# A change to a kernel

A Trainium2 kernel in Tile. Each change is traced through the code before it is run; then its result is given, and at the end why.

## The inputs

From the reference program:

~~~python
D_MODEL = 1024
BATCH = 1
SEQ = 512
DEPTH = 1
HEAD_DIM = 64
DIFF_HEADS = 4
DIFF_QK = 2 * HEAD_DIM
DIFF_V = 2 * HEAD_DIM
DIFF_WIDTH = DIFF_HEADS * DIFF_V
SWA_Q_HEADS = 8
SWA_KV_HEADS = 2
SWA_GROUP = SWA_Q_HEADS // SWA_KV_HEADS
SWA_WIDTH = SWA_Q_HEADS * HEAD_DIM
WINDOW = 128
BLOCK = 128
MIX_WIDTH = DIFF_WIDTH + SWA_WIDTH
N_ATT_HEADS = SWA_Q_HEADS + DIFF_HEADS
COL_DQ = DIFF_HEADS * DIFF_QK
COL_DK = DIFF_HEADS * DIFF_QK
COL_DV = DIFF_HEADS * DIFF_V
COL_SQ = SWA_Q_HEADS * HEAD_DIM
COL_SK = SWA_KV_HEADS * HEAD_DIM
COL_SV = SWA_KV_HEADS * HEAD_DIM
IN_WIDTH = COL_DQ + COL_DK + COL_DV + COL_SQ + COL_SK + COL_SV
SPLITS = (COL_DQ, COL_DQ + COL_DK, COL_DQ + COL_DK + COL_DV, COL_DQ + COL_DK + COL_DV + COL_SQ, COL_DQ + COL_DK + COL_DV + COL_SQ + COL_SK)
PEER_HEADS = 8
N_KEYS = 128
N_EXPERTS = N_KEYS * N_KEYS
PEER_QUERY = 256
PEER_HALF = PEER_QUERY // 2
PEER_TOPK = 16
PEER_CHUNK = 128
LN_EPS = 1e-5
DEEPNORM_ALPHA = (2 * DEPTH) ** 0.25
def setup_inputs(seed: int = 0) -> dict:
    key = jax.random.key(seed)
    ks = jax.random.split(key, 20)
    f32 = jnp.float32
    def nrm(k, shape, s):
        return jax.random.normal(k, shape, f32) * s
    col = jnp.arange(IN_WIDTH)
    is_v = ((col >= SPLITS[1]) & (col < SPLITS[2])) | (col >= SPLITS[4])
    col_scale = jnp.where(is_v, DEEPNORM_BETA, 1.0).astype(f32)
    L, D = DEPTH, D_MODEL
    return {
        "x": nrm(ks[0], (BATCH, SEQ, D), 1.0),
        "c": nrm(ks[1], (BATCH, D), 1.0),
        "w_ada": nrm(ks[2], (L, D, 6 * D), D ** -0.5),
        "b_ada": nrm(ks[3], (L, 6 * D), 0.01),
        "w_in": nrm(ks[4], (L, D, IN_WIDTH), D ** -0.5) * col_scale,
        "lambda_q1": nrm(ks[5], (L, HEAD_DIM), 0.1),
        "lambda_k1": nrm(ks[6], (L, HEAD_DIM), 0.1),
        "lambda_q2": nrm(ks[7], (L, HEAD_DIM), 0.1),
        "lambda_k2": nrm(ks[8], (L, HEAD_DIM), 0.1),
        "subln_g": 1.0 + nrm(ks[9], (L, DIFF_V), 0.02),
        "sinks": nrm(ks[10], (L, SWA_Q_HEADS), 0.5),
        "w_out": nrm(ks[11], (L, MIX_WIDTH, D), MIX_WIDTH ** -0.5 * DEEPNORM_BETA),
        "ln1_g": 1.0 + nrm(ks[12], (L, D), 0.02),
        "ln1_b": nrm(ks[13], (L, D), 0.02),
        "w_pq": nrm(ks[14], (L, D, PEER_HEADS * PEER_QUERY), D ** -0.5),
        "sub_keys": nrm(ks[15], (L, PEER_HEADS, 2, N_KEYS, PEER_HALF), PEER_HALF ** -0.5),
        "u_tab": nrm(ks[16], (L, N_EXPERTS, D), D ** -0.5 * DEEPNORM_BETA),
        "v_tab": nrm(ks[17], (L, N_EXPERTS, D), DEEPNORM_BETA),
        "ln2_g": 1.0 + nrm(ks[18], (L, D), 0.02),
        "ln2_b": nrm(ks[19], (L, D), 0.02),
    }
def setup_inputs(seed=0):
    import zlib
    import numpy as np
    out = dict(_drawn_inputs(seed))
    spreads = {}
    factors = {'b_ada': 4.283,
     'lambda_q1': 8.0,
     'lambda_k1': 3.389,
     'lambda_q2': 4.881,
     'lambda_k2': 6.329,
     'subln_g': 7.271,
     'sinks': 5.878,
     'ln2_g': 2.909,
     'ln2_b': 2.842}
    for name, (base, spread) in spreads.items():
        noise = np.random.default_rng([zlib.crc32(name.encode()), seed]).standard_normal(out[name].shape)
        drawn = base * np.exp(spread * noise) if base else spread * noise
        out[name] = __import__('jax').numpy.asarray(drawn.astype(out[name].dtype))
    for name, factor in factors.items():
        out[name] = (out[name] * factor).astype(out[name].dtype)
    return out
~~~

## The kernel

This version passes the check below. Parts that the changes do not touch are left out, as marked.

~~~python
import math
from contextlib import ExitStack
import numpy as np
import concourse.bass as bass
import concourse.tile as tile
from concourse import mybir
from concourse.masks import make_identity
from concourse._compat import with_exitstack
F32 = mybir.dt.float32
F32R = mybir.dt.float32r
BF = mybir.dt.bfloat16
I32 = mybir.dt.int32
U32 = mybir.dt.uint32
AF = mybir.ActivationFunctionType
OP = mybir.AluOpType
AX = mybir.AxisListType
P = 128
D = 1024
S = 512
NT = S // P
KB = D // P
H = 8
K16 = 16
# ... lines 24 to 40 stand in the diff
    dma = nc.sync.dma_start
    dbg = dbg or {}
    const = ctx.enter_context(tc.tile_pool(name="const", bufs=1))
    stream = ctx.enter_context(tc.tile_pool(name="stream", bufs=1))
    hpool = ctx.enter_context(tc.tile_pool(name="hpool", bufs=1))
    dram = ctx.enter_context(tc.tile_pool(name="dram", bufs=1, space=bass.MemoryType.DRAM))
    ident = const.tile([P, P], F32, name="ident")
    make_identity(nc, ident)
    iota = const.tile([P, P], F32, name="iota")
    mhalf = const.tile([P, 1], F32, name="mhalf")
    nc.vector.memset(mhalf, -0.5)
    modc = const.tile([P, 48], F32, name="modc")
    bada = const.tile([P, 48], F32, name="bada")
# ... lines 54 to 61 stand in the diff
            tc.add_manual_dep(ins.ins, pace[0].ins.name,
                              mybir.DependencyInfo(mybir.DependencyClass.NoSync, mybir.DependencyReason.DATA),
                              reason="spread over the blocks")
    def split(src, shape, eng_hi=None):
        hi = stream.tile(shape, F32R, name="hi", tag="hi", bufs=3)
        lo = stream.tile(shape, F32R, name="lo", tag="lo", bufs=3)
        nc.scalar.copy(hi, src)
        split.last = nc.vector.tensor_sub(lo, src, hi.bitcast(F32))
        return hi, lo
    def load_raw(src, shape):
        raw = stream.tile(shape, F32, name="raw", tag="raw", bufs=3)
        dma(raw, src)
        return raw
    def mm3(ps, lh, ll, rh, rl, first, last):
# ... lines 76 to 96 stand in the diff
    psA = pro.enter_context(tc.tile_pool(name="psA", bufs=8, space=bass.MemoryType.PSUM))
    def bank(shape=None):
        t = psA.tile([P, 512], F32, name="bank", tag="bank", bufs=8)
        return t
    def row_of(pool, cols, name):
        row = pool.tile([P, D], F32, name=name, tag=name)
        for g in range(2):
            ps = bank()
            for i in range(4):
                k = g * 4 + i
                nc.tensor.matmul(ps[:, i * P:(i + 1) * P], cols[:, k:k + 1].to_broadcast([P, P]), ident,
                                 start=True, stop=True)
            nc.scalar.copy(row[:, g * 512:(g + 1) * 512], ps)
        return row
    at_stack = ExitStack()
    mixp = at_stack.enter_context(tc.tile_pool(name="mixp", bufs=1, reuse_waits="tile"))
    mh = mixp.tile([P, KB, S], F32R, name="mh")
    ml = mixp.tile([P, KB, S], F32R, name="ml")
    gp_stack = ExitStack()
    at = gp_stack.enter_context(tc.tile_pool(name="at", bufs=1, reuse_waits="tile"))
    pg = gp_stack.enter_context(tc.tile_pool(name="pg", bufs=1, reuse_waits="tile"))
    csil = pg.tile([P, D], F32, name="csil")
    dma(csil, A["c"].partition_broadcast(P))
    nc.scalar.activation(csil, csil, AF.Silu)
    dma(bada, A["b_ada"])
    scale1 = const.tile([P, KB], F32, name="scale1")
    scale2 = const.tile([P, KB], F32, name="scale2")
    def gemv(which, b):
        n = which * KB + b
        c1 = slice(n, n + 1)
        w = pg.tile([P, D], F32, name="wada", tag="wada", bufs=3)
        dma(w, A["w_adaT"][n])
        junk = pg.tile([P, D], F32, name="junk", tag="junk", bufs=1)
        paced(nc.vector.scalar_tensor_tensor(junk, w, 1.0, csil, op0=OP.mult, op1=OP.mult, accum_out=modc[:, c1]))
        if which in (1, 4):
            sc = scale1 if which == 1 else scale2
            nc.vector.tensor_scalar(sc[:, b:b + 1], modc[:, c1], bada[:, c1], 1.0, op0=OP.add, op1=OP.add)
        else:
            nc.vector.tensor_add(modc[:, c1], modc[:, c1], bada[:, c1])
    def rest_mod():
        for w in (2, 4, 3, 5):
            for b in range(KB):
                gemv(w, b)
                yield
    def cols(which):
        return modc[:, which * KB:(which + 1) * KB]
    def drain(g, n=None):
        i = 0
        while n is None or i < n:
            try:
                next(g)
            except StopIteration:
                return False
            i += 1
        return True
    rest = rest_mod()
    dvn = at.tile([P, NT, 640], F32, name="dvn")
    def proj_T(src, pool, name, tag, bufs):
        hi, lo = split(load_raw(src, [P, KB, P]), [P, KB, P])
        ps = bank()
        for k in range(KB):
            mm3(ps, hi[:, k, :], lo[:, k, :], hh[:, k, :], hl[:, k, :], k == 0, k == KB - 1)
            if k % 2:
                yield
        t = pool.tile([P, S], F32, name=name, tag=tag, bufs=bufs)
        nc.scalar.copy(t, ps)
        return t
    pe_order = ExitStack()
    pe_order.enter_context(tc.manual_schedule(engines={mybir.EngineType.PE}))
    pv = [bank() for _ in range(NT)]
    pt4 = [bank() for _ in range(4)]
    for c in range(4):
        for j in range(2):
# ... lines 170 to 173 left out
            dma(xt, A["xT"][:, k, :])
            if j == 0:
                dv_hl = split(load_raw(A["w_dv"][c], [P, 2, 512]), [P, 2, 512])
                t4_hl = split(load_raw(A["w_k4"][c], [P, 2, 512]), [P, 2, 512])
            nc.vector.tensor_scalar(xt, xt, scale1[:, k:k + 1], modc[:, k:k + 1], op0=OP.mult, op1=OP.add)
            nc.scalar.copy(hh[:, k, :], xt)
            nc.vector.tensor_sub(hl[:, k, :], xt, hh[:, k, :].bitcast(F32))
            for t in range(NT):
# ... lines 182 to 187 left out
    for t in range(4):
        q = at.tile([P, S], F32, name="qk", tag="qk", bufs=6)
        nc.scalar.copy(q, pt4[t])
        qk4.append(q)
    for t in range(NT):
        nc.scalar.copy(dvn[:, t, 0:512], pv[t])
    dma(iota, A["iota"].partition_broadcast(P))
    subg = at.tile([P, P], F32, name="subg")
    dma(subg, A["subln_g"].partition_broadcast(P))
    nc.vector.tensor_scalar_mul(subg, subg, 1.0 - LAM0)
    sink = at.tile([P, 8], F32, name="sink")
    dma(sink, A["sinks"].partition_broadcast(P))
    lv = at.tile([P, 4, 64], F32, name="lv")
    dma(lv, A["lam"].partition_broadcast(P))
    lj = at.tile([P, 64], F32, name="lj")
    ls = at.tile([P, 2], F32, name="ls")
    for i in range(2):
        nc.vector.scalar_tensor_tensor(lj, lv[:, 2 * i, :], 1.0, lv[:, 2 * i + 1, :], op0=OP.mult, op1=OP.mult,
                                       accum_out=ls[:, i:i + 1])
    nc.scalar.activation(ls, ls, AF.Exp)
    nlam = at.tile([P, 1], F32, name="nlam")
    nc.vector.scalar_tensor_tensor(nlam, ls[:, 1:2], -LAM0, ls[:, 0:1], op0=OP.add, op1=OP.subtract)
    def to_mix_T(k, m):
        ps = bank()
        for t in range(NT):
            nc.tensor.transpose(ps[:, t * P:(t + 1) * P], m[:, t, :], ident)
        nc.scalar.copy(mh[:, k, :], ps)
# ... lines 215 to 217 left out
    def diff_a(h, dq, dk):
        bias = at.tile([P, S], F32, name="dbias", tag="dbias", bufs=2)
        dma(bias, A["dbias"][h])
        mx, nmx, z, rz = (small(n, [P, 8]) for n in ("mx", "nmx", "z", "rz"))
        cc = small("cc", [P, NT])
        av = at.tile([P, 10, P], F32, name="a", tag="a", bufs=2)
        for qb in (3, 2, 1, 0):
# ... lines 225 to 227 left out
            for m in range(2):
# ... lines 229 to 233 left out
                pace[0] = nc.vector.tensor_tensor_reduce(s[:, :nk], ps[:, :nk], bias[:, (3 - qb) * P:], op0=OP.add, op1=OP.max,
                                               scale=0.125, scalar=LOWEST, accum_out=mx[:, j:j + 1])
                sm.append(s)
            fill()
            nc.vector.tensor_scalar_mul(nmx[:, hs], mx[:, hs], -1.0)
            for m in range(2):
                j = 2 * qb + m
                nc.scalar.activation(sm[m][:, :nk], sm[m][:, :nk], AF.Exp, bias=nmx[:, j:j + 1],
                                     accum_out=z[:, j:j + 1])
            nc.vector.reciprocal(rz[:, hs], z[:, hs])
            nc.vector.scalar_tensor_tensor(cc[:, qb:qb + 1], z[:, 2 * qb:2 * qb + 1], rz[:, 2 * qb + 1:2 * qb + 2],
                                           nlam, op0=OP.mult, op1=OP.mult)
            o0 = qb * (qb + 1) // 2
            a = av[:, o0:o0 + qb + 1, :].rearrange("p k c -> p (k c)")
            nc.vector.scalar_tensor_tensor(a, sm[1][:, :nk], cc[:, qb:qb + 1], sm[0][:, :nk],
                                           op0=OP.mult, op1=OP.add)
# ... lines 250 to 254 left out
    def diff_b(h, st):
        av, rz = st
        pend = None
        ss = small("ss", [P, NT])
        o = at.tile([P, NT, P], F32, name="o", tag="o", bufs=2)
        po = bank()
        for qb in (3, 2, 1, 0):
# ... lines 262 to 264 left out
            for kb in range(qb + 1):
                nc.tensor.transpose(pt[:, kb * P:(kb + 1) * P], av[:, o0 + kb, :], ident)
            aT = at.tile([P, S], F32, name="aT", tag="aT", bufs=3)
            nc.scalar.copy(aT[:, :nk], pt[:, :nk])
# ... lines 269 to 274 left out
        for qb in range(NT):
            oj = at.tile([P, P], F32, name="oj", tag="oj", bufs=1)
            nc.scalar.activation(o[:, qb, :], po[:, qb * P:(qb + 1) * P], AF.Copy, scale=rz[:, 2 * qb:2 * qb + 1])
            nc.scalar.activation(oj, o[:, qb, :], AF.Square, accum_out=ss[:, qb:qb + 1])
        r = rsqrt_eps(at, ss, NT, 1.0 / P)
        for qb in range(NT):
            nc.vector.scalar_tensor_tensor(o[:, qb, :], o[:, qb, :], r[:, qb:qb + 1], subg, op0=OP.mult, op1=OP.mult)
        return h, o
    def swa_a(j, sq, sk):
        bias = at.tile([P, 2, 256], F32, name="wbias", tag="wbias", bufs=2)
        for g in range(2):
            dma(bias[:, g, :], A["wbias"][j + 4 * g])
        mx, nmx, z, rz, es = (small(n, [P, NT, 2]) for n in ("mx", "nmx", "z", "rz", "es"))
        sk2 = sink[:, j:j + 5:4]
        av = at.tile([P, NT, 2, 256], F32, name="a", tag="a", bufs=2)
        for qb in range(NT):
# ... lines 291 to 293 left out
            pss = [bank() for _ in range(2)]
# ... lines 295 to 299 left out
            for g in range(2):
                pg_ = pss[g][:, :nk]
                pace[0] = nc.vector.tensor_tensor_reduce(s[:, g, :nk], pg_, bias[:, g, 256 - nk:], op0=OP.add, op1=OP.max,
                                               scale=0.125, scalar=LOWEST, accum_out=mx[:, qb, g:g + 1])
# ... lines 304 to 307 left out
            for g in range(2):
                nc.scalar.activation(s[:, g, :nk], s[:, g, :nk], AF.Exp, bias=nmx[:, qb, g:g + 1],
                                     accum_out=z[:, qb, g:g + 1])
        nc.vector.tensor_add(es, nmx, sk2[:, None, :].to_broadcast([P, NT, 2]))
# ... lines 312 to 315 left out
    def swa_av(po, qb, aT):
        k0 = max(qb - 1, 0)
        nkb = qb + 1 - k0
        for g in range(2):
            for kb in range(nkb):
                c0 = qb * P + 64 * g
                nc.tensor.matmul(po[:, c0:c0 + 64], aT[:, g, kb * P:(kb + 1) * P],
                                 dvn[:, k0 + kb, 512 + 64 * g:576 + 64 * g], start=(kb == 0), stop=(kb == nkb - 1))
    def swa_b(j, st):
        av, rz = st
        pend = None
        o = at.tile([P, NT, P], F32, name="o", tag="o", bufs=2)
        po = bank()
        for qb in range(NT):
# ... lines 330 to 333 left out
            for g in range(2):
                for kb in range(nkb):
                    nc.tensor.transpose(pt[:, g * 256 + kb * P:g * 256 + (kb + 1) * P],
                                        av[:, qb, g, kb * P:(kb + 1) * P], ident)
            aT = at.tile([P, 2, 256], F32, name="waT", tag="aT", bufs=3)
            nc.scalar.copy(aT[:, :, :nk], pt.rearrange("p (g c) -> p g c", g=2)[:, :, :nk])
# ... lines 340 to 345 left out
        nc.vector.tensor_tensor(o.rearrange("p t (g e) -> p t g e", g=2),
                                po.rearrange("p (t g e) -> p t g e", t=NT, g=2),
                                rz[:, :, :, None].to_broadcast([P, NT, 2, 64]), op=OP.mult)
# ... lines 349 to 352 left out
    def out_mm(t, ks):
        ts_ = slice(t * P, (t + 1) * P)
        if t not in pw:
            pw[t] = [bank() for _ in range(2)]
        for k in ks:
# ... lines 358 to 360 left out
            yield
    def qk(b):
        return proj_T(A["w_inT"][b], at, "qk", "qk", 6)
    def filler():
        for u in (2, 3):
            q = yield from qk(u)
            k = yield from qk(4 + u)
            proj[u] = (q, k)
        svT = yield from proj_T(A["w_inT"][13], pg, "svT", "svT", 1)
        sk = yield from proj_T(A["w_inT"][12], at, "skp", "skp", 1)
        ps = bank()
        for t in range(NT):
            nc.tensor.transpose(ps[:, t * P:(t + 1) * P], svT[:, t * P:(t + 1) * P], ident)
        nc.scalar.copy(dvn[:, :, 512:640], ps.rearrange("p (t c) -> p t c", t=NT))
        for j in range(4):
            q = yield from qk(8 + j)
# ... lines 377 to 379 left out
    def fill():
        quota[0] += quota[1]
        while quota[0] >= 1.0:
            quota[0] -= 1.0
            if not drain(flow, 1):
                return
    stage_a, stage_b = {}, {}
    per = (5, 5, 7, 10, 5, 4, 4, 0, 0, 0)
    for u in range(10):
        while u < 8 and u not in proj:
            drain(flow, 1)
# ... lines 391 to 398 left out
        drain(rest, 4)
    drain(flow)
    drain(rest)
    gp_stack.close()
    lt = at_stack.enter_context(tc.tile_pool(name="lt", bufs=1, reuse_waits="tile"))
    for k in range(KB):
        raw = load_raw(A["w_out"][k], [P, D])
        hi = lt.tile([P, D], F32R, name=f"wo_h{k}")
        lo = lt.tile([P, D], F32R, name=f"wo_l{k}")
        nc.scalar.copy(hi, raw)
        nc.vector.tensor_sub(lo, raw, hi.bitcast(F32))
        wo.append((hi, lo))
    ln1g = lt.tile([P, D], F32, name="ln1g")
    dma(ln1g, A["ln1_g"].partition_broadcast(P))
    ln1b = lt.tile([P, D], F32, name="ln1b")
    dma(ln1b, A["ln1_b"].partition_broadcast(P))
    lnc = lt.tile([P, 2, KB], F32, name="lnc")
    dma(lnc, A["ln1_c"])
    hs_c = lt.tile([P, 2, KB], F32, name="hs_c")
    nc.vector.tensor_mul(hs_c[:, 0], lnc[:, 0], scale2)
    nc.vector.tensor_mul(hs_c[:, 1], lnc[:, 1], scale2)
    nc.vector.tensor_add(hs_c[:, 1], hs_c[:, 1], cols(3))
    g1row = row_of(lt, cols(2), "g1row")
    h2h = hpool.tile([P, KB, S], F32R, name="h2h", tag="hh")
    h2l = hpool.tile([P, KB, S], F32R, name="h2l", tag="hl")
    def post_ln(t):
        pre = lt.tile([P, D], F32, name="pre", tag="pre", bufs=2)
        xt = lt.tile([P, D], F32, name="xin", tag="xin", bufs=2)
        dma(xt, A["x"][t])
        def half(s, i):
            nc.vector.tensor_mul(pre[:, s], pw[t][i], g1row[:, s])
            nc.vector.scalar_tensor_tensor(pre[:, s], xt[:, s], ALPHA, pre[:, s], op0=OP.mult, op1=OP.add)
        normalize(lt, pre, half)
        return pre, xt
    def post_T(t, pre):
        for g in range(2):
            ps = bank()
            for j in range(4):
                k = 4 * g + j
                nc.tensor.transpose(ps[:, j * P:(j + 1) * P], pre[:, k * P:(k + 1) * P], ident)
            hT = lt.tile([P, 4, P], F32, name="hT", tag="hT", bufs=2)
            for j in range(4):
                k = 4 * g + j
                nc.scalar.activation(hT[:, j, :], ps[:, j * P:(j + 1) * P], AF.Identity,
                                     bias=hs_c[:, 1, k:k + 1], scale=hs_c[:, 0, k:k + 1])
            d = (slice(None), slice(4 * g, 4 * g + 4), slice(t * P, (t + 1) * P))
            nc.scalar.copy(h2h[d], hT)
            nc.vector.tensor_sub(h2l[d], hT, h2h[d].bitcast(F32))
    def post_x(t, pre, x1):
        nc.vector.tensor_mul(x1, pre, ln1g)
        nc.vector.tensor_add(x1, x1, ln1b)
        dma(x1_d[t], x1)
        if "x1" in dbg:
            dma(dbg["x1"][t * P:(t + 1) * P, :], x1)
        if t == 0:
            sc2row = row_of(lt, scale2, "rowtmp")
            h2 = pre
            nc.vector.tensor_mul(h2, x1, sc2row)
            sh2row = row_of(lt, cols(3), "rowtmp")
            nc.vector.tensor_add(h2, h2, sh2row)
            dma(h2_d, h2)
            g2row = row_of(lt, cols(5), "rowtmp")
            dma(g2_d, g2row[0:1, :])
    ln = {}
    drain(out_mm(0, range(KB)))
    ln[0] = post_ln(0)
    drain(out_mm(1, range(KB)))
    post_T(0, ln[0][0])
# ... lines 467 to 476 stand in the diff
    pe_order.close()
# ... lines 478 to 484 stand in the diff
    nc.vector.tensor_copy(lev, iota[:, 0:K16, None].to_broadcast([P, K16, K16]))
    def top16(src, v, ix):
        nc.vector.max(v[:, 0:8], src)
        nc.vector.max_index(ix[:, 0:8], v[:, 0:8], src)
        nc.vector.match_replace(src, v[:, 0:8], src, LOWEST)
        nc.vector.max(v[:, 8:16], src)
        nc.vector.max_index(ix[:, 8:16], v[:, 8:16], src)
    q_stack = ExitStack()
    pq = q_stack.enter_context(tc.tile_pool(name="pq", bufs=1, reuse_waits="tile"))
    skT = pq.tile([P, 16, NKEY], F32, name="skT")
    dma(skT, A["skT"])
    def scores(b, qT):
        ps = bank()
        for t in range(NT):
# ... lines 499 to 505 stand in the diff
        return split(load_raw(A["u_T"][e], [P, KB, P]), [P, KB, P])
# ... lines 507 to 512 stand in the diff
            mm3(ps, hi[:, k, :], lo[:, k, :], h2h[:, k, :], h2l[:, k, :], k == 0, k == KB - 1)
        qT = pq.tile([P, S], F32, name="qT", tag="qT", bufs=3)
        nc.scalar.copy(qT, ps)
        if b >= 14:
            early[b - 14] = u_split(b - 14)
        if prev:
            scores(*prev)
        prev = (b, qT)
# ... lines 521 to 539 stand in the diff
                                v4[:, :, 1, None, 0:8].to_broadcast([P, H, 7, 8]), op=OP.add)
# ... lines 541 to 556 stand in the diff
        nc.vector.tensor_copy(qf, pu)
        nc.vector.tensor_scalar(ex, pf, 72.0, 0.0, op0=OP.subtract, op1=OP.max)
        nc.vector.tensor_add(ab[:, 0], qf, ex)
        nc.vector.scalar_tensor_tensor(ex, qf, 8.0, ex, op0=OP.mult, op1=OP.add)
        nc.vector.tensor_scalar(qf, pf, 16.0, 8.0, op0=OP.is_ge, op1=OP.mult)
# ... lines 562 to 568 stand in the diff
            eq = pool.tile([P, H, K16, K16], BF, name="eq", tag="go", bufs=2)
            nc.vector.tensor_tensor(eq, ab[:, s, :, None, :].to_broadcast([P, H, K16, K16]),
                                    lev[:, None].to_broadcast([P, H, K16, K16]), op=OP.is_equal)
            yield 1.1
            nc.vector.tensor_mul(eq, eq, ixx)
            yield 1.1
            for w in (8, 4, 2):
# ... lines 576 to 720 stand in the diff
        else:
            hi, lo = (b[:, n - NKEY + 4, :] for b in tail[1:])
            nc.scalar.copy(hi, raw)
            nc.vector.tensor_sub(lo, raw, hi.bitcast(F32))
        a = acts.pop(e)
        if a is None:
# ... lines 727 to 742 stand in the diff
            mm3(pacc[t][f], wh[:, ts_], wl[:, ts_], hi[:, fs], lo[:, fs], n == 0, n == NKEY - 1)
    c2 = 0.0
# ... lines 745 to 758 stand in the diff
            g2r, ln2g, ln2b = (fin.tile([P, D], F32, name=nm) for nm in ("g2r", "ln2g", "ln2b"))
            dma(g2r, g2_d[0].partition_broadcast(P))
            dma(ln2g, A["ln2_g"].partition_broadcast(P))
            dma(ln2b, A["ln2_b"].partition_broadcast(P))
# ... lines 763 to 774 stand in the diff
                    nc.vector.scalar_tensor_tensor(pre[t][:, s], xr[t][:, s], ALPHA, pre[t][:, s],
                                                   op0=OP.mult, op1=OP.add)
                normalize(vp, pre[t], half)
                for f in range(2):
                    fs = slice(f * 512, (f + 1) * 512)
                    nc.vector.tensor_mul(pre[t][:, fs], pre[t][:, fs], ln2g[:, fs])
                    nc.vector.tensor_add(pre[t][:, fs], pre[t][:, fs], ln2b[:, fs])
                    dma(out[t][:, fs], pre[t][:, fs])
            finish(0, (acc0[:, 0:512], acc0[:, 512:1024]))
# ... lines 784 to 797 stand in the diff
    x = np.asarray(inp["x"])[0]
    w_in = np.asarray(inp["w_in"])[0]
    arr = {}
    arr["x"] = c(x.reshape(NT, P, D))
    arr["xT"] = c(x.T.reshape(KB, P, S).transpose(1, 0, 2))
    arr["c"] = c(np.asarray(inp["c"])[0])
    arr["w_adaT"] = c(np.asarray(inp["w_ada"])[0].T.reshape(48, P, D))
    arr["b_ada"] = c(np.asarray(inp["b_ada"])[0].reshape(48, P).T)
    def kblk(w):
        n = w.shape[1] // P
        return c(w.reshape(KB, P, n, P).transpose(2, 1, 0, 3))
    qk = [w_in[:, 0:1024]]
    sq = w_in[:, 1536:2048].reshape(D, 2, 4, 64)
    qk.append(sq.transpose(0, 2, 1, 3).reshape(D, 512))
    qk.append(w_in[:, 2048:2304])
    arr["w_inT"] = kblk(np.concatenate(qk, axis=1))
    arr["w_dv"] = c(w_in[:, 1024:1536].reshape(4, 2, P, 512).transpose(0, 2, 1, 3))
    k4 = np.concatenate([qk[0][:, o:o + P] for o in (0, 512, P, 512 + P)], axis=1)
    arr["w_k4"] = c(k4.reshape(4, 2, P, 512).transpose(0, 2, 1, 3))
    arr["lam"] = c(np.concatenate([np.asarray(inp[k])[0] for k in ("lambda_q1", "lambda_k1", "lambda_q2", "lambda_k2")]).reshape(4, 64))
    arr["subln_g"] = c(np.asarray(inp["subln_g"])[0])
    arr["sinks"] = c(np.asarray(inp["sinks"])[0])
    w_out = np.asarray(inp["w_out"])[0]
    swa = w_out[512:].reshape(2, 4, 64, D).transpose(1, 0, 2, 3).reshape(512, D)
    arr["w_out"] = c(np.concatenate([w_out[:512], swa]).reshape(KB, P, D))
    arr["ln1_c"] = c(np.stack([np.asarray(inp[k])[0].reshape(KB, P).T for k in ("ln1_g", "ln1_b")], axis=1))
    for k in ("ln1_g", "ln1_b", "ln2_g", "ln2_b"):
        arr[k] = c(np.asarray(inp[k])[0])
    arr["w_pqT"] = kblk(np.asarray(inp["w_pq"])[0])
    arr["skT"] = c(np.asarray(inp["sub_keys"])[0].reshape(16, NKEY, P).transpose(2, 0, 1))
    u = np.asarray(inp["u_tab"])[0]
    v = np.asarray(inp["v_tab"])[0]
    arr["u_tab"] = c(u)
    arr["v_tab"] = c(v)
    arr["u_T"] = c(u.reshape(NKEY, P, KB, P).transpose(0, 3, 2, 1))
    arr["v_blk"] = c(v.reshape(NKEY, P, D))
    arr["iota"] = np.arange(P, dtype=np.float32)
    slopes = np.exp2((-8.0 * np.arange(1, 13) / 12).astype(np.float32)).astype(np.float32)
    i = np.arange(P)[:, None]
    dist = (384 + i - np.arange(S)[None, :]).astype(np.float32)
    arr["dbias"] = np.stack([np.where(dist >= 0, -s * dist, np.float32(-1e30)) * np.float32(8) for s in slopes[8:]]).astype(np.float32)
    dist = (P + i - np.arange(2 * P)[None, :]).astype(np.float32)
    ok = (dist >= 0) & (dist < 128)
    arr["wbias"] = np.stack([np.where(ok, -s * dist, np.float32(-1e30)) * np.float32(8) for s in slopes[:8]]).astype(np.float32)
    return arr
def build(arrays, dbg_shapes=None):
    import concourse.bacc as _bacc
    nc = _bacc.Bacc("TRN2", target_bir_lowering=False, num_devices=1)
    A = {n: nc.dram_tensor(n, a.shape, mybir.dt.from_np(a.dtype), kind="ExternalInput").ap()
         for n, a in arrays.items()}
    out = nc.dram_tensor("out", (NT, P, D), F32, kind="ExternalOutput").ap()
    dbg = {n: nc.dram_tensor(n, s, F32, kind="ExternalOutput").ap() for n, s in (dbg_shapes or {}).items()}
    with tile.TileContext(nc) as tc:
        layer(tc, A, out, dbg)
    return nc
def kernel(**inputs):
    from concourse.bass_utils import run_bass_kernel_spmd as _run
# ... lines 855 to 857 left out
    return r.results[0]["out"].reshape(1, S, D)
~~~

## The check

Each version is built for the chip and then run in the instruction-level simulator with its race detector on. The run must end, and the outputs must be finite and agree with the reference within bounds. A version can fail by a data race, a semaphore race, a deadlock, NaN or inf, wrong values, a read of memory that it has not written, or a refusal by the build. The simulator fills memory that was never written with NaN and refuses most reads of bytes that still belong to an earlier tile. Tile gives a tile its slot at its first write; tiles of one tag take their slots in the order in which the code first writes them, while other ready work may be reordered; a deadlock over slots is found when the kernel is built.

## Change 1, to the kernel above

~~~diff
--- before.py
+++ after.py
@@ -24,17 +24,15 @@
 NKEY = 128
 DT = NT - 1
 TD = DT * P
-TG = 16
-NTG = TD // TG
 EPS = 1e-5
 ALPHA = 2.0 ** 0.25
 LAM0 = 0.8 - 0.6 * math.exp(-0.0)
 LOWEST = -3.0e38
-NB = 32
-GB = 8
-NS = 24
-GRATE = 1.25
+NB = 40
+GB = 4
 LAST = 6
+GBUF = 6
+ZC = 2048
 @with_exitstack
 def layer(ctx: ExitStack, tc: tile.TileContext, A, out, dbg=None):
     nc = tc.nc
@@ -54,8 +52,16 @@
     x1_d = [dram.tile([P, D], F32, name=f"x1_d{t}") for t in range(NT)]
     h2_d = dram.tile([P, D], F32, name="h2_d")
     g2_d = dram.tile([1, D], F32, name="g2_d")
-    a_d = [dram.tile([P, TD], F32, name=f"a_d{e}") for e in range(NS)]
-    g_d = dram.tile([NTG, P, NKEY, TG], F32, name="g_d")
+    a_d = [dram.tile([P, TD], F32, name=f"a_d{e}") for e in range(NKEY - NB)]
+    g_d = dram.tile([NKEY * P * TD, 1], F32, name="g_d")
+    zeros = const.tile([P, 512], F32, name="zeros")
+    nc.gpsimd.memset(zeros, 0.0)
+    zrows = g_d.rearrange("(p c r) o -> p c (r o)", p=P, r=ZC)
+    zleft = list(range(NKEY * TD // ZC))
+    def clear(n):
+        for c in zleft[:n]:
+            dma(zrows[:, c, :].rearrange("p (k r) -> p k r", r=512), zeros[:, None, :].to_broadcast([P, ZC // 512, 512]))
+        del zleft[:n]
     pace = [None]
     def paced(ins):
         if pace[0] is not None:
@@ -76,21 +82,21 @@
         nc.tensor.matmul(ps, lh, rh, start=first, stop=False)
         nc.tensor.matmul(ps, lh, rl, start=False, stop=False)
         nc.tensor.matmul(ps, ll, rh, start=False, stop=last)
-    def rsqrt_eps(pool, src, n, scale=1.0):
+    def rsqrt_eps(pool, src, n, scale=1.0, m=P):
         v = pool.tile([P, n], F32, name="rs_v", tag="rs_v", bufs=4)
-        nc.vector.tensor_scalar(v, src, scale, EPS, op0=OP.mult, op1=OP.add)
+        nc.vector.tensor_scalar(v[:m], src, scale, EPS, op0=OP.mult, op1=OP.add)
         r = pool.tile([P, n], F32, name="rs_r", tag="rs_r", bufs=4)
-        nc.gpsimd.tensor_tensor(r, v, mhalf.to_broadcast([P, n]), op=OP.pow)
-        return r
-    def normalize(pool, pre, half):
+        nc.gpsimd.tensor_tensor(r[:m], v[:m], mhalf[:m].to_broadcast([m, n]), op=OP.pow)
+        return r[:m]
+    def normalize(pool, pre, half, m=P):
         st = pool.tile([P, 2, 6], F32, name="ln_st", tag="ln_st", bufs=2)
         for i in range(2):
             half(slice(i * 512, (i + 1) * 512), i)
-            nc.vector.bn_stats(st[:, i, :], pre[:, i * 512:(i + 1) * 512])
+            nc.vector.bn_stats(st[:m, i, :], pre[:m, i * 512:(i + 1) * 512])
         mv = pool.tile([P, 2], F32, name="ln_mv", tag="ln_mv", bufs=2)
-        nc.vector.bn_aggr(mv, st)
-        r = rsqrt_eps(pool, mv[:, 1:2], 1)
-        nc.vector.tensor_scalar(pre, pre, mv[:, 0:1], r, op0=OP.subtract, op1=OP.mult)
+        nc.vector.bn_aggr(mv[:m], st[:m])
+        r = rsqrt_eps(pool, mv[:m, 1:2], 1, m=m)
+        nc.vector.tensor_scalar(pre[:m], pre[:m], mv[:m, 0:1], r, op0=OP.subtract, op1=OP.mult)
     hh = hpool.tile([P, KB, S], F32R, name="hh", tag="hh")
     hl = hpool.tile([P, KB, S], F32R, name="hl", tag="hl")
     pro = ExitStack()
@@ -467,10 +473,12 @@
     ln[1] = post_ln(1)
     post_x(0, *ln[0])
     drain(out_mm(2, range(KB)))
+    clear(4)
     post_T(1, ln[1][0])
     post_x(1, *ln[1])
     ln[2] = post_ln(2)
     drain(out_mm(3, range(KB)))
+    clear(4)
     post_T(2, ln[2][0])
     ln[3] = post_ln(3)
     post_T(3, ln[3][0])
@@ -478,7 +486,9 @@
     post_x(2, *ln[2])
     post_x(3, *ln[3])
     at_stack.close()
-    sel = ctx.enter_context(tc.tile_pool(name="sel", bufs=1, reuse_waits="tile"))
+    gath = ctx.enter_context(tc.tile_pool(name="gath", bufs=1, reuse_waits="tile"))
+    sel_stack = ExitStack()
+    sel = sel_stack.enter_context(tc.tile_pool(name="sel", bufs=1, reuse_waits="tile"))
     vals = sel.tile([P, NT, 16, K16], F32, name="vals")
     idxs = sel.tile([P, NT, 16, K16], U32, name="idxs")
     lev = sel.tile([P, K16, K16], BF, name="lev")
@@ -499,7 +509,7 @@
             nc.tensor.matmul(ps[:, t * P:(t + 1) * P], qT[:, t * P:(t + 1) * P], skT[:, b, :], start=True, stop=True)
         so = pq.tile([P, NT, NKEY], F32, name="so", tag="so", bufs=4)
         nc.scalar.copy(so.rearrange("p t n -> p (t n)"), ps)
-        for t in (1, 2, 3, 0):
+        for t in range(NT):
             top16(so[:, t, :], vals[:, t, b, :], idxs[:, t, b, :])
     early = {}
     def u_split(e):
@@ -507,6 +517,7 @@
     prev = None
     for b in range(16):
         raw = load_raw(A["w_pqT"][b], [P, KB, P])
+        clear(1)
         hi, lo = split(raw, [P, KB, P])
         ps = bank()
         for k in range(KB):
@@ -521,19 +532,18 @@
     scores(*prev)
     q_stack.close()
     pro.close()
-    psB = ctx.enter_context(tc.tile_pool(name="psB", bufs=1, space=bass.MemoryType.PSUM, reuse_waits="tile"))
+    psP = ctx.enter_context(tc.tile_pool(name="psP", bufs=1, space=bass.MemoryType.PSUM, reuse_waits="tile"))
     ring_stack = ExitStack()
     ring = ring_stack.enter_context(tc.tile_pool(name="ring", bufs=1, side="right", reuse_waits="tile"))
-    gath = ctx.enter_context(tc.tile_pool(name="gath", bufs=1, reuse_waits="tile"))
     acts = {}
     pace_next = [pace[0]]
-    def accbank():
-        return psB.tile([P, 512], F32, name="acc", tag="acc", bufs=6)
+    g_stack = ExitStack()
+    gp = g_stack.enter_context(tc.tile_pool(name="gp", bufs=1, reuse_waits="tile"))
     def topk(t, pool):
         v4 = vals[:, t].rearrange("p (h two) k -> p h two k", two=2)
-        ixb = sel.tile([P, H, 2, K16], BF, name="ixb", tag="ixb", bufs=1)
+        ixb = pool.tile([P, H, 2, K16], BF, name="ixb", tag="ixb", bufs=1)
         nc.vector.tensor_copy(ixb, idxs[:, t].rearrange("p (h two) k -> p h two k", two=2))
-        cand = sel.tile([P, H, 80], F32, name="cand", tag="cand", bufs=1)
+        cand = pool.tile([P, H, 80], F32, name="cand", tag="cand", bufs=1)
         nc.vector.tensor_tensor(cand[:, :, 0:16], v4[:, :, 0, 0:1].to_broadcast([P, H, 16]), v4[:, :, 1, :], op=OP.add)
         nc.vector.tensor_tensor(cand[:, :, 16:72].rearrange("p h (a b) -> p h a b", b=8),
                                 v4[:, :, 0, 1:8, None].to_broadcast([P, H, 7, 8]),
@@ -541,16 +551,16 @@
         nc.vector.tensor_tensor(cand[:, :, 72:80], v4[:, :, 0, 8:16], v4[:, :, 1, 0:1].to_broadcast([P, H, 8]),
                                 op=OP.add)
         yield 1.1
-        tv = sel.tile([P, H, K16], F32, name="tv", tag="tv", bufs=1)
-        tp = sel.tile([P, H, K16], U32, name="tp", tag="tp", bufs=1)
+        tv = pool.tile([P, H, K16], F32, name="tv", tag="tv", bufs=1)
+        tp = pool.tile([P, H, K16], U32, name="tp", tag="tp", bufs=1)
         for h in range(H):
             top16(cand[:, h, :], tv[:, h, :], tp[:, h, :])
             yield 0.75
-        pf = sel.tile([P, H, K16], F32, name="pf", tag="pf", bufs=1)
-        pu = sel.tile([P, H, K16], U32, name="pu", tag="pu", bufs=1)
-        ex = sel.tile([P, H, K16], F32, name="ex", tag="ex", bufs=1)
-        qf = sel.tile([P, H, K16], F32, name="qf", tag="qf", bufs=1)
-        ab = sel.tile([P, 2, H, K16], BF, name="ab", tag="ab", bufs=1)
+        pf = pool.tile([P, H, K16], F32, name="pf", tag="pf", bufs=1)
+        pu = pool.tile([P, H, K16], U32, name="pu", tag="pu", bufs=1)
+        ex = pool.tile([P, H, K16], F32, name="ex", tag="ex", bufs=1)
+        qf = pool.tile([P, H, K16], F32, name="qf", tag="qf", bufs=1)
+        ab = pool.tile([P, 2, H, K16], BF, name="ab", tag="ab", bufs=1)
         nc.vector.tensor_copy(pf, tp)
         nc.vector.tensor_scalar(pu, pf, 8.0, 8.0, op0=OP.max, op1=OP.subtract)
         nc.vector.tensor_scalar(pu, pu, 3, None, op0=OP.logical_shift_right)
@@ -562,7 +572,7 @@
         nc.vector.tensor_sub(pf, pf, qf)
         nc.vector.tensor_sub(ab[:, 1], pf, ex)
         yield 1.8
-        i01 = sel.tile([P, 2, H, K16], F32, name="i01", tag="i01", bufs=2)
+        i01 = pool.tile([P, 2, H, K16], F32, name="i01", tag="i01", bufs=2)
         for s in range(2):
             ixx = pool.tile([P, H, K16, K16], BF, name="ixx", tag="go", bufs=2)
             nc.scalar.copy(ixx, ixb[:, :, s, :, None].to_broadcast([P, H, K16, K16]))
@@ -576,145 +586,132 @@
                 nc.vector.tensor_add(eq[:, :, 0:w, :], eq[:, :, 0:w, :], eq[:, :, w:2 * w, :])
             nc.vector.tensor_add(i01[:, s], eq[:, :, 0, :], eq[:, :, 1, :])
             yield 1.4
-        g = sel.tile([P, H, K16], F32, name="g", tag="g", bufs=2)
+        g = pool.tile([P, H, K16], F32, name="g", tag="g", bufs=2)
         nc.vector.tensor_sub(g, tv, tv[:, :, 0:1].to_broadcast([P, H, K16]))
         nc.scalar.activation(g, g, AF.Exp)
-        zg = sel.tile([P, H], F32, name="zg", tag="zg", bufs=1)
+        zg = pool.tile([P, H], F32, name="zg", tag="zg", bufs=1)
         nc.vector.tensor_reduce(zg, g, axis=AX.X, op=OP.add)
         nc.vector.reciprocal(zg, zg)
         nc.vector.tensor_mul(g, g, zg[:, :, None].to_broadcast([P, H, K16]))
         yield 1.0
         return i01, g
-    iota8 = sel.tile([P, P, 8], BF, name="iota8")
-    nc.scalar.copy(iota8, iota[:, :, None].to_broadcast([P, P, 8]))
-    def make_g(t, pool):
-        i01, g = best[t]
-        ps = accbank()
-        nc.tensor.transpose(ps[:, 0:P], i01[:, 0].rearrange("p h k -> p (h k)"), ident)
-        nc.tensor.transpose(ps[:, P:2 * P], i01[:, 1].rearrange("p h k -> p (h k)"), ident)
-        nc.tensor.transpose(ps[:, 2 * P:3 * P], g.rearrange("p h k -> p (h k)"), ident)
-        iT = pool.tile([P, 3, P], F32, name="iT", tag="iT", bufs=1)
-        nc.scalar.copy(iT.rearrange("p a t -> p (a t)"), ps[:, :3 * P])
-        iTb = pool.tile([P, P], BF, name="iTb", tag="iTb", bufs=1)
-        nc.scalar.copy(iTb, ps[:, :P])
-        for tg in range(P // TG):
-            stage = pool.tile([P, NKEY, TG], F32, name="stage", tag="stage", bufs=2)
-            for q in range(TG // 8):
-                t0 = tg * TG + q * 8
-                oh0 = pool.tile([P, P, 8], BF, name="oh0", tag="oh0", bufs=2)
-                nc.vector.tensor_tensor(oh0, iTb[:, None, t0:t0 + 8].to_broadcast([P, P, 8]), iota8, op=OP.is_equal)
-                oh1 = pool.tile([P, 8, P], F32, name="oh1", tag="oh1", bufs=2)
-                nc.vector.tensor_tensor(oh1, iT[:, 1, t0:t0 + 8, None].to_broadcast([P, 8, P]),
-                                        iota[:, None, :].to_broadcast([P, 8, P]), op=OP.is_equal)
-                go = pool.tile([P, 8, P], F32, name="go", tag="go", bufs=2)
-                for i in range(8):
-                    nc.scalar.activation(go[:, i, :], oh0[:, :, i], AF.Copy, scale=iT[:, 2, t0 + i:t0 + i + 1])
-                for u in range(2):
-                    ps = accbank()
-                    for i in range(4):
-                        nc.tensor.matmul(ps[:, i * P:(i + 1) * P], oh1[:, 4 * u + i, :], go[:, 4 * u + i, :],
-                                         start=True, stop=True)
-                    w = q * 8 + u * 4
-                    (nc.scalar.copy if u == 0 else nc.vector.tensor_copy)(
-                        stage[:, :, w:w + 4].rearrange("p i t -> p t i"), ps.rearrange("p (t i) -> p t i", t=4))
-                if q < TG // 8 - 1:
-                    yield
-            dma(g_d[(t - 1) * (P // TG) + tg], stage)
-            yield
     best = {}
-    budget = [0.0]
-    def all_topk(pool):
-        for t in (1, 0, 2, 3):
-            best[t] = yield from topk(t, pool)
-    def all_g(pool, tk):
-        for t in range(1, NT):
-            while t not in best:
-                budget[0] -= next(tk, 0.0)
-            yield from make_g(t, pool)
+    lists = {}
     acc0 = gath.tile([P, D], F32, name="acc0")
     h2n = gath.tile([P, D], F32, name="h2n")
     dma(h2n, h2_d)
-    def gather_tile(pool):
-        i01, g = best[0]
-        ef = gath.tile([P, P], F32, name="ef")
-        nc.vector.scalar_tensor_tensor(ef, i01[:, 0].rearrange("p h k -> p (h k)"), float(NKEY),
-                                       i01[:, 1].rearrange("p h k -> p (h k)"), op0=OP.mult, op1=OP.add)
-        ei = gath.tile([P, P], I32, name="ei")
-        nc.vector.tensor_copy(ei, ef)
-        w0 = gath.tile([P, P], F32, name="w0")
-        nc.vector.tensor_copy(w0, g.rearrange("p h k -> p (h k)"))
+    pcol = gath.tile([P, NT], F32, name="pcol")
+    junk = gp.tile([P, P], F32, name="junk")
+    nc.vector.scalar_tensor_tensor(junk, ident, 1.0, iota, op0=OP.mult, op1=OP.mult, accum_out=pcol[:, 1:2])
+    for t in range(2, NT):
+        nc.vector.tensor_scalar_add(pcol[:, t:t + 1], pcol[:, 1:2], float((t - 1) * P))
+    ef = gath.tile([P, P], F32, name="ef")
+    def all_topk(pool):
+        for t in (1, 0, 2, 3):
+            i01, g = yield from topk(t, pool)
+            nc.vector.scalar_tensor_tensor(ef, i01[:, 0].rearrange("p h k -> p (h k)"), float(NKEY),
+                                           i01[:, 1].rearrange("p h k -> p (h k)"), op0=OP.mult, op1=OP.add)
+            gk = gath.tile([P, P], F32, name=f"gk{t}")
+            nc.vector.tensor_copy(gk, g.rearrange("p h k -> p (h k)"))
+            ix = gath.tile([P, P], I32, name=f"ix{t}")
+            if t:
+                nc.vector.tensor_scalar(ef, ef, float(TD), pcol[:, t:t + 1], op0=OP.mult, op1=OP.add)
+            nc.vector.tensor_copy(ix, ef)
+            lists[t] = ix, gk
+            yield 1.0
+    def scatter():
+        done = []
+        for t in range(1, NT):
+            while t not in lists:
+                yield None
+            ix, gk = lists[t]
+            before = []
+            for h in range(H):
+                group = []
+                for k in range(K16):
+                    j = h * K16 + k
+                    ins = nc.gpsimd.indirect_dma_start(
+                        out=g_d, out_offset=bass.IndirectOffsetOnAxis(ap=ix[:, j:j + 1], axis=0),
+                        in_=gk[:, j:j + 1], in_offset=None, compute_op=OP.add)
+                    if done:
+                        tc.declare_no_dep(ins.ins, group="gate", keep=before,
+                                          reason="other tokens, or other experts of the same head")
+                    for b in before:
+                        tc.add_manual_dep(ins.ins, b.name,
+                                          mybir.DependencyInfo(mybir.DependencyClass.Sync, mybir.DependencyReason.DATA),
+                                          reason="the sums of one token, head after head")
+                    tc.add_to_no_dep_group("gate", ins.ins)
+                    done.append(ins.ins)
+                    group.append(ins.ins)
+                    yield 1.05
+                before = group
+    def fetch(tab, col):
+        b = gath.tile([P, D], F32, name="gb", tag="gb", bufs=GBUF)
+        nc.gpsimd.indirect_dma_start(out=b, out_offset=None, in_=A[tab],
+                                     in_offset=bass.IndirectOffsetOnAxis(ap=col, axis=0))
+        return b
+    def gather_rows():
+        while 0 not in lists:
+            yield None
+        ei, w0 = lists[0]
         dots = gath.tile([P, P], F32, name="dots")
-        yield 0.6
-        def fetch(tab, j):
-            b = gath.tile([P, D], F32, name="gb", tag="gb", bufs=4)
-            nc.gpsimd.indirect_dma_start(out=b, out_offset=None, in_=A[tab],
-                                         in_offset=bass.IndirectOffsetOnAxis(ap=ei[:, j:j + 1], axis=0))
-            return b
         for j in range(P):
-            b = fetch("u_tab", j)
+            b = fetch("u_tab", ei[:, j:j + 1])
             paced(nc.vector.scalar_tensor_tensor(b, b, 1.0, h2n, op0=OP.mult, op1=OP.mult,
                                                  accum_out=dots[:, j:j + 1]))
             yield 1.25
         nc.scalar.activation(dots, dots, AF.Gelu)
         nc.vector.tensor_mul(w0, w0, dots)
         for j in range(P):
-            b = fetch("v_tab", j)
+            b = fetch("v_tab", ei[:, j:j + 1])
             if j == 0:
                 paced(nc.vector.tensor_scalar_mul(acc0, b, w0[:, 0:1]))
             else:
                 paced(nc.vector.scalar_tensor_tensor(acc0, b, w0[:, j:j + 1], acc0, op0=OP.mult, op1=OP.add))
-            yield 1.2
+            yield 1.25
     def pull(gen, us):
         while us > 0:
             try:
-                us -= next(gen)
+                cost = next(gen)
             except StopIteration:
                 return us
+            if cost is None:
+                return 0.0
+            us -= cost
         return us
     def u_block(e):
         hi, lo = early.pop(e) if e in early else u_split(e)
-        ps = psB.tile([P, TD], F32, name="st", tag="st", bufs=2)
+        ps = psP.tile([P, TD], F32, name="st", tag="st", bufs=2)
         for k in range(KB):
             mm3(ps, hi[:, k, :], lo[:, k, :], h2h[:, k, P:], h2l[:, k, P:], k == 0, k == KB - 1)
         pace[0], pace_next[0] = pace_next[0], split.last
         a = ring.tile([P, TD], F32, name="a_r", tag="a_r", bufs=NB + 1)
         nc.scalar.activation(a, ps, AF.Gelu)
         acts[e] = a
-    def keep(e):
-        if NB <= e < NB + NS:
-            dma(a_d[e - NB], acts[e])
+        if e >= NB:
+            dma(a_d[e - NB], a)
             acts[e] = None
-    g_stack = ExitStack()
-    gp = g_stack.enter_context(tc.tile_pool(name="gp", bufs=1, reuse_waits="tile"))
-    tk = all_topk(gp)
-    gg = all_g(gp, tk)
-    c1 = c2 = 0.0
-    gt = None
-    for e in range(NB + NS):
+    tk, sc, gt = all_topk(gp), scatter(), gather_rows()
+    c0 = c1 = c2 = 0.0
+    for e in range(NKEY):
         u_block(e)
-        keep(e)
-        budget[0] = pull(tk, budget[0] + (1.8 if 1 not in best else 1.8))
-        if 1 in best:
-            c1 += GRATE
-            while c1 >= 1.0:
-                c1 -= 1.0
-                drain(gg, 1)
-        if 0 in best:
-            if gt is None:
-                gt = gather_tile(gp)
-            c2 = pull(gt, c2 + 0.8)
-    drain(gg)
+        c0 = pull(tk, c0 + 2.4)
+        c1 = pull(sc, c1 + 3.4)
+        c2 = pull(gt, c2 + 1.1)
+    pull(tk, 1e9)
+    pull(sc, 1e9)
     g_stack.close()
+    sel_stack.close()
     v_stack = ExitStack()
     vp = v_stack.enter_context(tc.tile_pool(name="vp", bufs=1, reuse_waits="tile"))
-    pacc = [[accbank() for _ in range(2)] for _ in range(DT)]
-    order = list(range(NB)) + list(range(NB + NS, NKEY)) + list(range(NB, NB + NS))
+    pacc = [[psP.tile([P, 512], F32, name=f"pacc{t}{f}") for f in range(2)] for t in range(DT)]
+    g_rows = g_d.rearrange("(e p t) o -> p e (t o)", p=P, t=TD)
     def g_load(e):
-        gl = vp.tile([P, NTG, GB * TG], F32, name="gl", tag="gl", bufs=2)
-        dma(gl, g_d.rearrange("g p i t -> p g (i t)")[:, :, e * TG:(e + GB) * TG])
+        gl = vp.tile([P, GB, TD], F32, name="gl", tag="gl", bufs=2)
+        dma(gl, g_rows[:, e:e + GB, :])
         return gl
     def v_block(n):
-        e = order[n]
+        e = n
         raw = load_raw(A["v_blk"][e], [P, D])
         if n < NKEY - 4:
             hi, lo = split(raw, [P, D])
@@ -727,16 +724,15 @@
             a = vp.tile([P, TD], F32, name="a_b", tag="a_b", bufs=2)
             dma(a, a_d[e - NB])
         w = vp.tile([P, TD], F32, name="w", tag="w", bufs=2)
-        i = e % GB
-        nc.vector.tensor_mul(w.rearrange("p (g t) -> p g t", t=TG), a.rearrange("p (g t) -> p g t", t=TG),
-                             gl[:, :, i * TG:(i + 1) * TG])
+        nc.vector.tensor_mul(w, a, gl[:, e % GB, :])
         wp, nb = (vp, 4) if n < NKEY - 3 else (tail[0], 3)
         wh = wp.tile([P, TD], F32R, name="wh", tag="wh", bufs=nb)
         wl = wp.tile([P, TD], F32R, name="wl", tag="wl", bufs=nb)
         nc.scalar.copy(wh, w)
         pace[0], pace_next[0] = pace_next[0], nc.vector.tensor_sub(wl, w, wh.bitcast(F32))
         return n, hi, lo, wh, wl
-    def v_mm(t, n, hi, lo, wh, wl, halves=(0, 1)):
+    def v_mm(t, blk, halves=(0, 1)):
+        n, hi, lo, wh, wl = blk
         ts_ = slice(t * P, (t + 1) * P)
         for f in halves:
             fs = slice(f * 512, (f + 1) * 512)
@@ -745,14 +741,11 @@
     tail = [None]
     last = []
     for n in range(NKEY):
-        if order[n] % GB == 0:
-            gl = g_load(order[n])
-        if n + NB + NS < NKEY:
-            u_block(n + NB + NS)
-            c2 = pull(gt, c2 + 3.2)
-        else:
-            c2 = pull(gt, c2 + 1.2)
+        if n % GB == 0:
+            gl = g_load(n)
+        c2 = pull(gt, c2 + 2.0)
         if n == NKEY - 16:
+            pull(gt, 1e9)
             ring_stack.close()
             fin = ctx.enter_context(tc.tile_pool(name="fin", bufs=1, side="right", reuse_waits="tile"))
             tail[0] = fin
@@ -763,12 +756,10 @@
             xr = [fin.tile([P, D], F32, name=f"xr{t}") for t in range(NT)]
             for t in range(NT):
                 dma(xr[t], x1_d[t])
-            pre = [h2n] + [fin.tile([P, D], F32, name=f"pre{t}") for t in range(DT)]
+            pre = [h2n] + [fin.tile([P, D], F32, name=f"pre{t}") for t in range(1, NT)]
             hi4 = hpool.tile([P, 4, D], F32R, name="hi4", tag="hh")
             lo4 = hpool.tile([P, 4, D], F32R, name="lo4", tag="hl")
             tail += [hi4, lo4]
-        if n == NKEY - 12:
-            pull(gt, 1e9)
             def finish(t, src):
                 def half(s, f):
                     nc.vector.tensor_mul(pre[t][:, s], src[f], g2r[:, s])
@@ -784,14 +775,14 @@
         blk = v_block(n)
         if n < NKEY - LAST:
             for t in range(DT):
-                v_mm(t, *blk)
+                v_mm(t, blk)
         else:
             last.append(blk)
     for t in range(DT):
         for f in range(2):
             for blk in last:
-                v_mm(t, *blk, halves=(f,))
-        finish(t + 1, pacc[t])
+                v_mm(t, blk, halves=(f,))
+        finish(1 + t, pacc[t])
     v_stack.close()
 def layout(inp):
     c = np.ascontiguousarray
~~~

### Trace

1. Hunks in order.
- Constants: `NB` 40, `GB` 4, `GBUF` 6, `ZC` 2048.
- `a_d` grows to 88 tiles; `g_d` becomes flat `[128*128*384, 1]`; new `zeros` and `clear`.
- `rsqrt_eps`, `normalize` gain `m=P` slices.
- Two `clear(4)` calls.
- `gath` opens before `sel`; `sel` becomes closable.
- `top16` tile order changes.
- `clear(1)` in each of 16 trips.
- `psB` becomes `psP`; `gp` opens earlier; `topk` tiles move from `sel` to `gp`.
- `make_g` and `all_g` go; `pcol`, `ef`, `gk`, `ix`, `scatter` (accumulating indirect DMAs into `g_d`) and `gather_rows` come; all 128 `u_block` calls run first.
- `pacc` named tiles, `g_rows`, `gl` as `[P, 4, 384]`, `e = n`.
- `v_mm` signature; `pull(gt, 1e9)` and `finish` move to n = 112.

2. Clearing. Is all of `g_d` zero before it is accumulated into? `zrows` has p = 128, r = 2048, so c = 49152/2048 = 24, equal to `len(zleft)`. The calls give 4 + 4 + 16 = 24: chunks 0–3, 4–7, then 8 to 23, chunk 23 at b = 15. Destinations are disjoint. `zeros` is written by `nc.gpsimd.memset` in SBUF first. The source repeats with step 0, and the Trainium skill, "DMA: Bandwidth & Descriptors", allows a source to repeat. No unwritten element remains.

3. Slices with `m`. No caller passes `m`, so every `[:m]` covers 128 partitions. The `top16` order only permutes independent work.

4. Indices. `junk = ident * iota` summed gives `pcol[p,1] = p`; `pcol[:,2] = p+128`, `pcol[:,3] = p+256`. `pcol[:,0]` is never written, and `if t:` keeps it from being read. The index is `(i0*128 + i1)*384 + pcol`; its maximum is 16383*384 + 383 = 6,291,455, the last row and below 2^24, hence exact in fp32. `g_rows` splits `(e p t)`: e = i0, p = i1, t the token less 128. `u_T[e]` holds experts e*128 + p, and `u_block` uses tokens `P:`. So `gl[:, e % GB, :]` matches `a` element for element. For t = 0, `ix0` holds the plain expert number up to 16383, a valid row of `u_tab`. `ef` is one tile, rewritten per t after the traced copy into `ix{t}`; each `gk{t}` and `ix{t}` has its own name.

5. Scatter against scatter. Can two accumulates meet on the same bytes unordered? The same skill page warns that an accumulating DMA loses a write landing between its read and its write, and that indices inside one DMA must be unique.
- Inside one DMA the 128 partitions are 128 tokens, distinct modulo 384.
- Inside one head, the 16 picks are distinct positions among 80 distinct pairs, so distinct experts (ties aside).
- Across heads an expert may repeat. For h = 1, each DMA gets a `Sync` edge to all 16 of `before` (h = 0). For h = 7 the edges go to h = 6, whose DMAs started only after h = 5 completed, so the chain is transitive.
- Across tiles `before = []` drops the edges, but the token offsets are 0–127, 128–255 and 256–383, which are disjoint.
Every possible overlap is covered by `add_manual_dep`.

6. Scatter against clears. The first scatter skips `declare_no_dep` (`done` is empty) and keeps its dependencies on the 24 clears. Later ones waive only `group="gate"`, and the clears are never added to that group. The skill page also places semaphore waits on the issuing sequencer before dispatch, so Pool DMAs issued after the first one follow that wait too.

7. `g_load` against scatter. `pull(sc, 1e9)` traces all 384 scatters before `g_load(0)`. `g_load` declares no waiver, so its read of `g_d` is tracked against the writers. No `add_manual_dep` edge chains a later scatter to the h = 7 groups of tiles 1 and 2. The implementation of `declare_no_dep` is not printed, and the Trainium skill does not say how a waived writer stays in the history; the printed lines remove edges only for scatter instructions.

8. Generators. `topk` costs 1.1 + 6 + 1.8 + 7.2 + 1.0, plus 1.0, so 18.1 per tile. At 2.4 per trip `lists[1]` appears near e = 7, `lists[0]` near 15, `lists[3]` near 30. `scatter` and `gather_rows` yield `None` until then, and `pull` returns 0.0. Scatter needs 403 at 3.4 per trip and ends near e = 126. The gather needs 320 and ends near n = 98, with `pull(gt, 1e9)` ahead of `finish(0, …)` as a guard. `acc0` is first written at j = 0; `h2n` is overwritten as `pre[0]` only after the `dots` reads are traced. `gather_rows` touches only `gath`, so closing `gp` and `sel` takes nothing from it.

9. Slots. `a_r` has 41 slots: e = 0..39 hold 40, e = 40 takes the last and frees it through `dma(a_d[0], a)`; e = 127 writes `a_d[87]`. `v_block` pops ring tiles for n < 40 and reloads `a_d[n-40]` after, well before the ring closes at 112. `gl` loads at n = 0, 4, …, 124, the last covering 124:128. The held blocks 122–127 use 3 of 4 `wh` slots in `vp` and 3 in `fin`, and 2 of 3 `hi` slots plus four rows of `hi4`, written after the last read of `h2h`. `paced` edges point to earlier-traced DVE instructions. No cycle forms.

10. PSUM. `psA` is closed by `pro.close()`. `st` takes 2 banks (1536 B each), six `pacc` tiles take 6: 8 of 8. The removed `make_g` had been the other user of `acc`, and its waits guarded only its own tiles. Each `pacc` group starts with `n == 0`.

11. SBUF, bytes per partition, limit about 212,800, small tiles padded to 32. Base: const 3,552 (2,048 of it `zeros`) + stream 36,864 + hpool 32,768 = 73,184.
- Output-projection phase: mixp 32,768 + lt 102,976 (65,536 + 8,192 + 128 + 4,096 + 16,384 + 4,096 + 4,096 + 448) gives 208,928, which is about 3,900 under.
- Selection: gath 37,920 + sel 8,704 + ring 62,976 + gp 18,464 gives 201,248.
- V phase: gath + ring + vp 31,168 gives 205,248; `fin` (50,176) is smaller than the ring.
- The attention total needs lines left out; growth there is 2,048.
All formed sums fit.

12. Weighing. No certain fault appears: clearing is complete, indices are exact and in range, and banks and space fit. The riskiest new access is the accumulating scatter into `g_d`, closed by the `add_manual_dep(..., Sync, ...)` loop over `before` and by the token offset in `pcol`. A race on `g_d` (step 7, or a detector that counts each scatter as covering the whole tensor) is the chief remaining possibility, then a refusal by the build. The forecast is a pass.

Verdict before the run: it passes the check (chance of passing: 62 in 100).

### Result

The version passed the check. It also gave the right result on a Trainium2 chip.

## Why change 1 passed

A near version failed with a data race:

~~~text
RaceCondition: Single-core race (core 0)
READ(g_d_170) without proper synchronization with prior op WRITE(g_d_170) that updates DMASW1_49 to 576, but this READ only waited on DMASW1_49 >= 560. Both are SDMA packets (numbered per (queue, engine) ring, over the whole run, in the order their producers registered them): prior is packet #281 on SWDGE queue 0 (qPoolDynamic) engine 5; current is packet #285 on SWDGE queue 0 (qPoolDynamic) engine 5: same ring (engine 5), but no packet from #281 up to (not including) #285 carries DMB, and a bit on the later packet itself orders nothing before it. Remedy: DMB on the earlier packet (or one betw [cut]
[cut]
~~~

From that version to this one:

~~~diff
--- before.py
+++ after.py
@@ -637,4 +637,8 @@
                         tc.declare_no_dep(ins.ins, group="gate", keep=before,
                                           reason="other tokens, or other experts of the same head")
+                    for b in before:
+                        tc.add_manual_dep(ins.ins, b.name,
+                                          mybir.DependencyInfo(mybir.DependencyClass.Sync, mybir.DependencyReason.DATA),
+                                          reason="the sums of one token, head after head")
                     tc.add_to_no_dep_group("gate", ins.ins)
                     done.append(ins.ins)
~~~

The weakest place is the accumulating scatter into `g_d`. Two heads of one token can pick the same expert, and so the same element. `declare_no_dep` waives ordering among scatters. The loop `for b in before: tc.add_manual_dep(..., Sync, ...)` makes each DMA wait for all 16 DMAs of the previous head.

The rule comes from the Trainium skill, "DMA: Bandwidth & Descriptors": a DMA that reads what an earlier one wrote must wait on that DMA's completion semaphore, because a shared engine or queue does not order them.

The near version lacks that loop and has only `keep=before`. Both packets in its message are on SWDGE queue 0, and only `scatter` touches `g_d` from GpSimd (`clear` and `g_load` use `nc.sync`). The READ is therefore the read half of a scatter. It waited for `DMASW1_49 >= 560`, while the write lands at 576, one DMA increment of 16 later. The added loop adds edges only between different heads of one tile, and with it the report is gone, which fits a pair from two heads of one tile; that they met on one token's expert fits the index but is not printed. Why `keep=before` falls short is not printed.

The message offers DMB as a remedy. The skill leaves barrier bits to the descriptor generators and gives authors the semaphore. The near version on a chip: not run.

Scatters that no edge or chain of edges orders differ in expert (same head) or in `pcol` offset (other tiles).

The trace in hindsight. Step 5 decided it: it named the `Sync` loop over `before`, the lines the near version lacks. It did not ask whether `keep=before` alone would suffice; the near run shows it does not.

Step 3 is false in "No caller passes `m`": `normalize` calls `rsqrt_eps(..., m=m)`. The value is still 128, so the conclusion stands.

Steps 6 and 7 rested on the unprinted `declare_no_dep`, and step 11 left the attention total to left-out lines. The pass settles these doubts: the detector reported no race between the scatters and the clears or `g_load`, it did not flag the edge-free scatters, and the build accepted the space.

To carry over. When accumulating indirect DMAs into one tensor are released with `declare_no_dep`, list which pairs can hit the same element. Check that each such pair has an explicit completion wait, directly or through a chain, since `keep=before` and a shared queue were not enough here.
